# A change to a kernel

A Trainium2 kernel in Tile. Each change is traced through the code before it is run; then its result is given, and at the end why.

## The inputs

From the reference program:

~~~python
D_MODEL = 1024
BATCH = 1
SEQ = 256
DEPTH = 1
D_MIX = 2 * D_MODEL
D_SSD = D_MIX // 2
D_SC = D_MIX - D_SSD
SSD_HEADDIM = 64
SSD_HEADS = D_SSD // SSD_HEADDIM
SSD_GROUPS = 4
SSD_HPG = SSD_HEADS // SSD_GROUPS
SSD_STATE = 128
SSD_CONV = 4
D_XBC = D_SSD + 2 * SSD_GROUPS * SSD_STATE
CHUNK = 128
SC_GROUPS = 16
SC_CONV = 3
N_META = 16
META_PAD = CHUNK - N_META
IN_COLS = D_SSD + D_XBC + SSD_HEADS + 3 * D_SC
N_EXPERT_GROUPS = 4
EXPERTS_PER_GROUP = 4
N_EXPERTS = N_EXPERT_GROUPS * EXPERTS_PER_GROUP
TOP_K = 2
D_EXPERT = 512
EPS = 1e-6
kernel_name = "hymba_ssd_shortconv_hier_moe_block"
_drawn_inputs = setup_inputs
def setup_inputs(seed: int = 0) -> dict:
    key = jax.random.key(seed)
    ks = jax.random.split(key, 24)
    f32 = jnp.float32
    nrm = lambda k, shp, s: (jax.random.normal(k, shp, f32) * s)
    dt0 = jnp.exp(jax.random.uniform(ks[6], (DEPTH, SSD_HEADS), f32, np.log(1e-3), np.log(1e-1)))
    return {
        "x": jax.random.normal(ks[0], (BATCH, SEQ, D_MODEL), f32),
        "meta_tokens": nrm(ks[1], (N_META, D_MODEL), 1.0),
        "norm_mix": 1.0 + nrm(ks[2], (DEPTH, D_MODEL), 0.02),
        "w_in": nrm(ks[3], (DEPTH, D_MODEL, IN_COLS), D_MODEL ** -0.5),
        "ssd_conv_w": nrm(ks[4], (DEPTH, SSD_CONV, D_XBC), SSD_CONV ** -0.5),
        "ssd_conv_b": nrm(ks[5], (DEPTH, D_XBC), 0.02),
        "dt_bias": dt0 + jnp.log(-jnp.expm1(-dt0)),
        "A_log": jnp.log(jax.random.uniform(ks[7], (DEPTH, SSD_HEADS), f32, 1.0, 16.0)),
        "D_skip": 1.0 + nrm(ks[8], (DEPTH, SSD_HEADS), 0.1),
        "ssd_norm": 1.0 + nrm(ks[9], (DEPTH, D_SSD), 0.02),
        "sc_conv_w": nrm(ks[10], (DEPTH, SC_CONV, D_SC), SC_CONV ** -0.5),
        "sc_norm": 1.0 + nrm(ks[11], (DEPTH, D_SC), 0.02),
        "w_out": nrm(ks[12], (DEPTH, D_MIX, D_MODEL), D_MIX ** -0.5),
        "norm_ffn": 1.0 + nrm(ks[13], (DEPTH, D_MODEL), 0.02),
        "router_group_w": nrm(ks[14], (DEPTH, D_MODEL, N_EXPERT_GROUPS), D_MODEL ** -0.5),
        "router_group_b": nrm(ks[15], (DEPTH, N_EXPERT_GROUPS), 0.01),
        "router_expert_w": nrm(ks[16], (DEPTH, D_MODEL, N_EXPERTS), D_MODEL ** -0.5),
        "router_expert_b": nrm(ks[17], (DEPTH, N_EXPERTS), 0.01),
        "expert_w_gate": nrm(ks[18], (DEPTH, N_EXPERTS, D_MODEL, D_EXPERT), D_MODEL ** -0.5),
        "expert_w_up": nrm(ks[19], (DEPTH, N_EXPERTS, D_MODEL, D_EXPERT), D_MODEL ** -0.5),
        "expert_w_down": nrm(ks[20], (DEPTH, N_EXPERTS, D_EXPERT, D_MODEL), D_EXPERT ** -0.5),
        "norm_final": 1.0 + nrm(ks[21], (D_MODEL,), 0.02),
    }
def setup_inputs(seed=0):
    import zlib
    import numpy as np
    out = dict(_drawn_inputs(seed))
    spreads = {}
    factors = {'ssd_conv_b': 2.734,
     'ssd_norm': 2.791,
     'sc_norm': 4.348,
     'norm_ffn': 3.066,
     'router_group_b': 64.0,
     'router_expert_b': 6.744,
     'norm_final': 7.586}
    for name, (base, spread) in spreads.items():
        noise = np.random.default_rng([zlib.crc32(name.encode()), seed]).standard_normal(out[name].shape)
        drawn = base * np.exp(spread * noise) if base else spread * noise
        out[name] = __import__('jax').numpy.asarray(drawn.astype(out[name].dtype))
    for name, factor in factors.items():
        out[name] = (out[name] * factor).astype(out[name].dtype)
    return out
~~~

## The kernel

This version passes the check below. Parts that the changes do not touch are left out, as marked.

~~~python
import concourse.bass as bass
import concourse.tile as tile
from concourse import mybir
from concourse._compat import with_exitstack
from contextlib import ExitStack, nullcontext
F32 = mybir.dt.float32
F32R = mybir.dt.float32r
BF = mybir.dt.bfloat16
I32 = mybir.dt.int32
AF = mybir.ActivationFunctionType
OP = mybir.AluOpType
AX = mybir.AxisListType
PSUM = bass.MemoryType.PSUM
DRAM = bass.MemoryType.DRAM
L, NM, S, D = 272, 16, 256, 1024
# ... lines 16 to 22 stand in the diff
    return bass.AP(tensor=ap.tensor, offset=ap.offset + offset, ap=dims)
@with_exitstack
def body(ctx, tc, x, meta_tokens, norm_mix, w_in, ssd_conv_w, ssd_conv_b, dt_bias, A_log, D_skip,
         ssd_norm, sc_conv_w, sc_norm, w_out, norm_ffn, router_group_w, router_group_b,
# ... lines 27 to 29 left out
    V, A, G, T = nc.vector, nc.scalar, nc.gpsimd, nc.tensor
    ctx.enter_context(tc.manual_schedule())
    cp = ctx.enter_context(tc.tile_pool(name="consts", bufs=1))
    ps = ctx.enter_context(tc.tile_pool(name="psum", bufs=2, space=PSUM))
    dr = ctx.enter_context(tc.tile_pool(name="dram", bufs=1, space=DRAM))
    ring = ctx.enter_context(tc.tile_pool(name="ring", bufs=RING))
    def dump(name, ap):
        if dbg is not None and name in dbg:
            nc.sync.dma_start(dbg[name], ap)
    def slot(name, pool=None):
        return (pool or ring).tile([128, 2048], F32, name=name, tag="S")
    def bank(tag, name):
        return ps.tile([128, 512], F32, name=name, tag=tag, bufs=2)
    acc = [[ps.tile([128, 512], F32, name="acc%d%d" % (b, n), bufs=1) for n in range(2)] for b in range(2)]
    CH = [("B", 2048), ("C", 2560), ("xs0", 1024), ("xs1", 1536), ("z0", 0), ("z1", 512),
          ("c0", 4112), ("h0", 5136), ("b0", 3088), ("c1", 4624), ("h1", 5648), ("b1", 3600)]
    NIN = 2 * len(CH)
    NW = NIN + 8
    stream, home = {}, {}
    nload = [0, 0]
    def load(n, pool=None):
        for j in range(nload[0], min(nload[0] + n, NW + 96)):
            nload[0] += 1
            if pool is None:
                nload[1] += 1
            home[j] = pool
            w = slot("w%d" % j, pool)
            if j < NIN:
                w = w.rearrange("p (k c) -> p k c", k=KT)
                q = 2 if j == 0 else 1
                for i in range(q):
                    nc.sync.dma_start(w[:, :, i * (256 // q):(i + 1) * (256 // q)],
                                      raw(w_in, CH[j // 2][1] + 256 * (j % 2) + i * (256 // q),
                                          [[6160, 128], [128 * 6160, KT], [1, 256 // q]]))
            elif j < NW:
                w = w.rearrange("p (k c) -> p k c", k=2)
                nc.sync.dma_start(w, raw(w_out, (j - NIN) * 256 * D, [[D, 128], [128 * D, 2], [1, D]]))
            else:
                pair, r = divmod(j - NW, 12)
                kind, q = divmod(r, 4)
                src = (expert_w_gate, expert_w_up, expert_w_down)[kind]
                w = w.rearrange("p (s c) -> p s c", s=2)
                for c in range(0, 1024, 512 if j == NW + 95 else 1024):
                    n = 512 if j == NW + 95 else 1024
                    nc.sync.dma_start(w[:, :, c:c + n], raw(src, 2 * pair * D * 512 + 1024 * q + c,
                                                            [[4096, 128], [D * 512, 2], [1, n]]))
            stream[j] = w
    idt = cp.tile([128, 128], F32, name="idt")
    eps = cp.tile([128, 1], F32, name="eps")
    sl = cp.tile([128, CAP], F32, name="sl")
    gf = cp.tile([128, KT], F32, name="gf")
    rk = cp.tile([128, 2, NE], F32, name="rk")
    comb = cp.tile([128, 2, NE], F32, name="comb")
    G.iota(sl, pattern=[[1, CAP]], base=-1024, channel_multiplier=0, allow_small_or_imprecise_dtypes=True)
    fcol = cp.tile([128, KT], F32, name="fcol")
    lg = cp.tile([128, 2, 20], F32, name="lg")
    cnt = cp.tile([128, 2, 5, 4], F32, name="cnt")
    selg = cp.tile([128, 2, 4], F32, name="selg")
    eu = ExitStack()
    up = eu.enter_context(tc.tile_pool(name="upool", bufs=1, side="right"))
    es = ExitStack()
    bp = es.enter_context(tc.tile_pool(name="bconsts", bufs=1))
    wk = es.enter_context(tc.tile_pool(name="bwork", bufs=2))
    def small(name, cols=L):
        return wk.tile([128, L], F32, name=name, tag="s", bufs=3)[:, :cols]
    v = {}
    xt = slot("xt").rearrange("p (b d) -> p b d", b=2)
    sA = slot("sA")
    gmix, mt = sA[:, 0:1024], sA[:NM, 1024:2048]
    st = slot("sB")
    pr, jp, half, half2 = (st[:, 128 * i:128 * i + 128] for i in range(4))
    selr = st[:, 512:768].rearrange("p (a c) -> p a c", a=2)
    wdt = st[:, 768:896].rearrange("p (k c) -> p k c", k=KT)
    wdp = st[:, 1024:2048].rearrange("p (k c) -> p k c", k=KT)
    sC = slot("sC")
# ... lines 105 to 112 stand in the diff
    nc.sync.dma_start(xt[:, 1, :], raw(x, 128 * D, [[D, 128], [1, D]]))
    nc.sync.dma_start(wdt, raw(w_in, 3072, [[6160, 128], [128 * 6160, KT], [1, 16]]))
    load(1)
    dtb = bp.tile([16, 1], F32, name="dtb")
    nc.sync.dma_start(dtb, raw(dt_bias, 0, [[1, 16], [1, 1]]))
    row = lambda p, n: raw(p, 0, [[128, n], [1, 128]])
# ... lines 119 to 125 stand in the diff
    nc.sync.dma_start(dsk, raw(D_skip, 0, [[1, 2], [2, 8]]))
    nc.sync.dma_start(gf, raw(norm_ffn, 0, [[KT, 128], [1, KT]]))
    nc.sync.dma_start(fcol, raw(norm_final, 0, [[KT, 128], [1, KT]]))
    nc.sync.dma_start(wgr, raw(router_group_w, 0, [[4, 128], [512, KT], [1, 4]]))
    nc.sync.dma_start(wer, raw(router_expert_w, 0, [[16, 128], [2048, KT], [1, 16]]))
    rbias = bp.tile([128, 20], F32, name="rbias")
    nc.sync.dma_start(rbias[:, 0:4], raw(router_group_b, 0, [[0, 128], [1, 4]]))
    nc.sync.dma_start(rbias[:, 4:20], raw(router_expert_b, 0, [[0, 128], [1, 16]]))
    V.memset(eps, EPS)
    warm = bp.tile([128, 1], F32, name="warm")
    A.activation(warm, eps, AF.Sqrt)
    G.iota(jp, pattern=[[1, 128]], base=0, channel_multiplier=-1, allow_small_or_imprecise_dtypes=True)
    G.iota(half[:2], pattern=[[1, 128]], base=64, channel_multiplier=-64, allow_small_or_imprecise_dtypes=True)
    G.iota(mask[:, 0:256], pattern=[[1, 256]], base=16, channel_multiplier=-1, allow_small_or_imprecise_dtypes=True)
    G.iota(mask[:, 256:400], pattern=[[1, 144]], base=0, channel_multiplier=-1, allow_small_or_imprecise_dtypes=True)
    lowm = bp.tile([128, 4, 4], F32, name="lowm")
    G.iota(lowm, pattern=[[1, 4], [-1, 4]], base=0, channel_multiplier=0, allow_small_or_imprecise_dtypes=True)
# ... lines 143 to 151 stand in the diff
    V.memset(mean[:, 1], 0.0)
    V.memset(mean[0:64, 1, 0:16], 1.0 / 64)
    V.memset(mean[64:128, 1, 16:32], 1.0 / 64)
    V.tensor_scalar(idt, jp, 0.0, None, op0=OP.is_equal)
    V.tensor_scalar(upper, jp, 0.0, None, op0=OP.is_ge)
    V.tensor_scalar(nupper, jp, 0.0, -1.0, op0=OP.is_ge, op1=OP.mult)
    V.tensor_scalar(below, jp, 0.0, None, op0=OP.is_lt)
    sup = bp.tile([128, 128], BF, name="sup")
    V.tensor_scalar(sup, jp, 0.0, None, op0=OP.is_gt)
    uh = up.tile([128, KT, L], F32R, name="uh")
    ul = up.tile([128, KT, L], F32R, name="ul")
    rows_of = {0: (xt[:, 0], 128, NM), 1: (xt[:, 1], 128, NM + 128), 2: (mt, NM, 0)}
    un, rr = {}, {}
    un01 = slot("un")
# ... lines 166 to 174 stand in the diff
        src, rows, _ = rows_of[b]
        V.reciprocal(rr[b][:rows], rr[b][:rows])
        V.scalar_tensor_tensor(un[b][:rows], src, rr[b][:rows], gmix[:rows], op0=OP.mult, op1=OP.mult)
    def x_part(b):
        for n in range(2):
            T.matmul(acc[b][n], idt, xt[:, b, 512 * n:512 * (n + 1)], start=True, stop=False, skip_group_check=True)
    def u_turn(b):
        _, rows, t0 = rows_of[b]
        ps_ = []
        for q in range(2):
            p = bank(("pj", "m")[q], "up").rearrange("p (k t) -> p k t", k=4)[:, :, :rows]
            for i in range(4):
                k = 4 * q + i
                T.transpose(p[:, i], un[b][:rows, k * 128:(k + 1) * 128], idt[:rows, :rows])
            ps_.append(p)
        for q, p in enumerate(ps_):
            A.activation(uh[:, 4 * q:4 * q + 4, t0:t0 + rows], p, AF.Copy)
        return ps_
    def u_low(b, ps_):
        _, rows, t0 = rows_of[b]
        for q, p in enumerate(ps_):
            V.tensor_tensor(ul[:, 4 * q:4 * q + 4, t0:t0 + rows], p,
                            uh[:, 4 * q:4 * q + 4, t0:t0 + rows].bitcast(F32), op=OP.subtract)
# ... lines 198 to 201 left out
    NU = len(units)
    units += [("o", NIN + k // 2, k, 0) for k in range(16)]
    at = {(u[0], u[2]): i for i, u in enumerate(units)}
    parts = {}
    def split_hi(i):
        if i >= len(units) or i in parts:
# ... lines 208 to 213 left out
        f = slot("f%d" % i).bitcast(F32R)
        h, l = f[:, 0:1024], f[:, 1024:2048]
        if name != "o":
            h, l = (t.rearrange("p (k c) -> p k c", k=KT) for t in (h, l))
# ... lines 218 to 227 stand in the diff
        name, j, c, _ = units[i]
        src, h, l = parts[i][:3]
        (G if on_pool(name, c) else V).tensor_tensor(l, src, h.bitcast(F32), op=OP.subtract)
        if name == "o":
            yh, yl = parts[i][3:]
            V.tensor_tensor(yl, yt(c), yh.bitcast(F32), op=OP.subtract)
    def project(i):
        name, j, c, t0 = units[i]
        _, wh, wl = parts.pop(i)
        p = bank("pj", "p_%s_%d" % (name, c))[:, :L - t0]
        n = 0
        for st_, mv in ((wh, uh), (wh, ul), (wl, uh)):
            for k in range(KT):
                T.matmul(p, st_[:, k, :], mv[:, k, t0:], start=(n == 0), stop=(n == 3 * KT - 1))
                n += 1
        return p
    def out_product(i, b, ns=(0, 1)):
        wh, wl, yh, yl = parts[i][1:]
        for st_, mv in ((yh, wh), (yl, wh), (yh, wl)):
            for n in ns:
                T.matmul(acc[b][n], st_[:, 128 * b:128 * (b + 1)], mv[:, 512 * n:512 * (n + 1)],
                         start=False, stop=False, skip_group_check=True)
# ... lines 250 to 258 stand in the diff
        for b in range(2):
            T.transpose(tp[:, 16 * b:16 * b + 16], araw[:, 128 * b:128 * (b + 1)], idt[:16, :16])
        T.transpose(tp[:16, 32:48], araw[:, 256:272], idt[:16, :16])
# ... lines 262 to 264 left out
        V.scalar_tensor_tensor(ab, at_, -1.0, at_, op0=OP.mult, op1=OP.max)
        A.activation(ee, ab, AF.Exp, scale=-1.0)
    def dt_softplus(n):
        hp = ab
        if n == 0:
            V.tensor_scalar(s2, ee, 2.0, None, op0=OP.add)
            V.reciprocal(s2, s2)
            V.tensor_mul(s2, s2, ee)
            V.tensor_mul(zz, s2, s2)
            V.tensor_scalar(hp, zz, 1.0 / 17, None, op0=OP.mult)
        else:
# ... lines 276 to 287 stand in the diff
        T.matmul(kp[:, 32:48], nupper, dA[:, 1], start=True, stop=True)
        T.matmul(kp[:16, 48:64], nones, dA[:, 1], start=True, stop=False)
        T.matmul(kp[:16, 48:64], nupper[:16, :16], dA[:16, 2], start=False, stop=True)
        T.matmul(kp[:16, 256:368], dA[:, 0], upper[:, 16:128], start=True, stop=True)
        T.matmul(kp[:16, 368:496], dA[:, 1], upper, start=True, stop=True)
        T.matmul(kp[:16, 496:512], dA[:, 1], ones, start=True, stop=False)
        T.matmul(kp[:16, 496:512], dA[:16, 2], upper[:16, :16], start=False, stop=True)
        aT = wk.tile([128, 512], F32, name="r", tag="r")[:16, :S]
# ... lines 296 to 298 left out
        adr = dr.tile([16, S], F32, name="adr")
        nc.sync.dma_start(adr, aT)
        for a in range(2):
            v["abc", a] = slot("abc%d" % a).rearrange("p (h q) -> p h q", h=8)
            nc.sync.dma_start(v["abc", a], raw(adr, 8 * S * a, [[0, 128], [S, 8], [1, S]]))
        dump("dtt", dtt)
        dump("aT", aT)
    dcol = bp.tile([128, 8], F32, name="dcol")
    col = bp.tile([128, 128], F32, name="col")
    sel = bp.tile([128, 2, 128], F32R, name="sel")
    wr = bp.tile([128, KT, 32], F32, name="wr")
    four = bp.tile([128, 32], F32, name="four")
# ... lines 311 to 321 left out
        V.tensor_scalar(mask, mask, 0.0, None, op0=OP.is_ge)
    def columns2():
        V.tensor_scalar(half2[:2], half[:2], 64.0, None, op0=OP.is_ge)
        V.tensor_scalar(half[:2], half[:2], 128.0, None, op0=OP.is_lt)
# ... lines 326 to 330 left out
    def columns5():
        V.tensor_reduce(four, idt.rearrange("p (a c) -> p c a", a=4), axis=AX.X, op=OP.add)
        V.tensor_copy(selr[:, 0], four[:, 0:1].to_broadcast([128, 128]))
        V.tensor_copy(selr[:, 1, 0:64], four[:, 0:1].to_broadcast([128, 64]))
        V.tensor_copy(selr[:, 1, 64:128], four[:, 16:17].to_broadcast([128, 64]))
        V.tensor_copy(sel, selr)
    def columns3():
        V.tensor_tensor(wr[:, :, 0:4], wgr, gfr[:, :, None].to_broadcast([128, KT, 4]), op=OP.mult)
        V.tensor_tensor(wr[:, :, 4:20], wer, gfr[:, :, None].to_broadcast([128, KT, 16]), op=OP.mult)
        V.memset(wr[:, :, 20:32], 0.0)
        V.tensor_scalar(lowm, lowm, 0.0, 2e-38, op0=OP.is_le, op1=OP.mult)
    def xs_(t):
        return v["xs", t // 4][:, t % 4]
    def yt(t, n=1):
        y = v["y", t // 8]
        return y[:, t % 8] if n == 1 else y[:, t % 8:t % 8 + n]
    def cb_part(g):
        Ct, cbm = v["Ct"], v["cbm"]
        p = bank("m", "cbp")
        T.matmul(p[:, 0:256], Bt[:, g, 0:128], Ct[:, g], start=True, stop=True)
        T.matmul(p[:, 256:400], Bt[:, g, 128:256], Ct[:, g, 112:256], start=True, stop=True)
        T.matmul(p[:16, 400:416], Bt[:, g, 256:272], Ct[:, g, 240:256], start=True, stop=True)
# ... lines 353 to 358 stand in the diff
        T.transpose(p[:16, 2], xs_(t)[:, 256:272], idt)
        f = slice(128 * t, 128 * (t + 1))
        V.tensor_tensor(v["xdt"][:, 0:2, f].rearrange("p b (h d) -> p b h d", h=2),
                        p[:, 0:2].rearrange("p b (h d) -> p b h d", h=2),
                        dtt[:, 0:2, 2 * t:2 * t + 2][:, :, :, None].to_broadcast([128, 2, 2, 64]), op=OP.mult)
        V.tensor_tensor(v["xdt2"][:, f].rearrange("p (h d) -> p h d", h=2),
                        p[:16, 2].rearrange("p (h d) -> p h d", h=2),
                        dtt[:16, 2, 2 * t:2 * t + 2][:, :, None].to_broadcast([16, 2, 64]), op=OP.mult)
    def decay2():
        seg2 = v["seg2"]
        for a in range(2):
            V.tensor_tensor(seg2[:, 8 * a:8 * a + 8], v["abc", a][:16, :, 240:256],
                            kk[:16, 48 + 8 * a:56 + 8 * a][:, :, None].to_broadcast([16, 8, 16]), op=OP.add)
        V.tensor_scalar(seg2, seg2, 0.0, None, op0=OP.min)
        A.activation(seg2, seg2, AF.Exp)
    def decay(g):
        seg = v["seg", g % 2]
        for i in range(4):
            h = 4 * g + i
            a = v["abc", h // 8][:, h % 8]
            V.tensor_scalar(seg[:, i, 0:112], a[:, 0:112], kk[:, h:h + 1], 0.0, op0=OP.add, op1=OP.min)
            V.tensor_scalar(seg[:, i, 112:256], a[:, 112:256], kk[:, 16 + h:17 + h], 0.0, op0=OP.add, op1=OP.min)
            V.tensor_scalar(seg[:, i, 256:400], a[:, 112:256], kk[:, 32 + h:33 + h], 0.0, op0=OP.add, op1=OP.min)
    def decay_exp(g):
        A.activation(v["seg", g % 2], v["seg", g % 2], AF.Exp)
    def decay_cb(g):
        seg, seg2, cbm = v["seg", g % 2], v["seg2"], v["cbm"]
        V.tensor_tensor(seg, seg, cbm[:, g, 0:400][:, None, :].to_broadcast([128, 4, 400]), op=OP.mult)
        V.tensor_tensor(seg2[:, 4 * g:4 * g + 4], seg2[:, 4 * g:4 * g + 4],
                        cbm[:16, g, 400:416][:, None, :].to_broadcast([16, 4, 16]), op=OP.mult)
    def y_part(g):
        seg, seg2, xdt, xdt2 = v["seg", g % 2], v["seg2"], v["xdt"], v["xdt2"]
        yp = bank("m", "yp").rearrange("p (t q) -> p t q", t=2)
        for tt in range(2):
            t = 2 * g + tt
            for w in range(3):
                for hf in range(2):
# ... lines 396 to 401 left out
                    elif w == 1:
                        T.matmul(o[:, 112:256], xdt[:, 1, f], seg[:, i, 256:400], start=False, stop=False,
                                 tile_position=tpos)
                    else:
                        T.matmul(o[:, 240:256], xdt2[:, f], seg2[:, 4 * g + i], start=False, stop=True,
                                 tile_position=tpos)
# ... lines 408 to 418 left out
    def sums(key, t, n, kind):
        q = bank("m", "nq")[:, :S]
        for i in range(4):
            for a in range(n):
                T.matmul(q[32 * i:32 * i + 32], mean[:, kind], v["ysq", t // 8][:, t % 8 + n * i + a], start=(a == 0), stop=(a == n - 1),
                         tile_position=(0, 32 * i))
        r = small("nr", S)
        A.activation(r, q, AF.Sqrt, bias=eps)
# ... lines 427 to 429 left out
        V.tensor_tensor(rl, r, rh.bitcast(F32), op=OP.subtract)
        rr[key] = (rh, rl)
    def scaled(key, t, n, kind, i, gcol):
        q = bank("m", "nb")[:, :S]
        rows = slice(32 * i, 32 * i + 32)
# ... lines 435 to 481 left out
    B, C, X0, Z = at["B", 0], at["C", 0], at["xs0", 0], at["z0", 0]
# ... lines 483 to 496 left out
    before(Z + 1, 0, decay2)
    for g in range(4):
        s_ = Z + 1 + 3 * g
# ... lines 500 to 503 left out
    before(Z + 13, 0, z_silu)
    before(Z + 14, 0, y_gate, 0)
    before(Z + 15, 0, y_gate, 1)
    before(Z + 16, 0, squares, 0, 4)
    before(Z + 17, 0, squares, 4, 4)
    before(Z + 18, 0, sums, "ssd", 0, 2, 0)
    for i in range(4):
        before(Z + 20 + i, 0, scaled, "ssd", 0, 2, 0, i, gssd)
    before("c1", 2, sums, 0, 8, 1, 1)
    for i in range(4):
        before(at["h1", i], 0, scaled, 0, 8, 1, 1, i, gsc)
    before("o", 2, sums, 1, 12, 1, 1)
    for i in range(4):
        before("o", 4 + i, scaled, 1, 12, 1, 1, i, gsc[:, 4:8])
    END = len(units)
# ... lines 519 to 525 stand in the diff
    def hold(i):
        for first_, _, *a in HELD:
            if first_ == i and a:
                w = slot("h%d" % len(v))
                v[a[0]] = w if len(a) == 1 else w[:, 0:a[1] * a[2]].rearrange("p (a b) -> p a b", a=a[1])
        if i == C:
            v["Ct"] = v["CX"][:, 0:1024].rearrange("p (g t) -> p g t", g=4)
            v["xdt2"] = v["CX"][:16, 1024:2048]
# ... lines 534 to 539 stand in the diff
        load(max(0, min(left(k) for k in range(i + 1, END + 1)) - nload[1]))
    u_rstd(2)
    u_rstd(0)
# ... lines 543 to 598 left out
    ss = bp.tile([128, 2, 2], F32, name="ssh")
    rs = bp.tile([128, 2], F32, name="rsh")
# ... lines 601 to 612 left out
    def h_rstd(b):
# ... lines 614 to 616 left out
        A.activation(hh[:, b], hh[:, b], AF.Copy, scale=rs[:, b:b + 1])
    def logits(b, q):
        if q == 0:
            lp[b] = bank("pj", "lp")
        for i in range(4):
            T.matmul(lp[b][32 * i:32 * i + 32, 0:128], wr[:, 4 * q + i], hT[b, q][:, 128 * i:128 * i + 128],
                     start=(q == 0), stop=(q == 1), tile_position=(0, 32 * i))
# ... lines 624 to 626 left out
    def logits_sum(b):
        T.matmul(rp[:, 32 * b:32 * b + 32], part[b], four, start=True, stop=True)
        V.scalar_tensor_tensor(lg[:, b], rp[:, 32 * b:32 * b + 20], rs[:, b:b + 1], rbias, op0=OP.mult, op1=OP.add)
    def places(b):
        l5 = lg[:, b].rearrange("p (s i) -> p s i", i=4)
        gt = small("gt", 80).rearrange("p (s i j) -> p s i j", i=4, j=4)
        V.tensor_tensor(gt, l5[:, :, None, :].to_broadcast([128, 5, 4, 4]),
                        l5[:, :, :, None].to_broadcast([128, 5, 4, 4]), op=OP.subtract)
        V.tensor_tensor(gt, gt, lowm[:, None].to_broadcast([128, 5, 4, 4]), op=OP.is_ge)
        V.tensor_reduce(cnt[:, b], gt, axis=AX.X, op=OP.add)
        V.scalar_tensor_tensor(mem[:, b].rearrange("p (g i) -> p g i", g=4), cnt[:, b, 1:5], 1.5,
                               cnt[:, b, 0][:, :, None].to_broadcast([128, 4, 4]), op0=OP.is_lt, op1=OP.is_gt)
    def ranks(b):
        p = rp[:, 64 + 16 * b:80 + 16 * b]
        T.matmul(p, sup, mem[:, b], start=True, stop=(b == 0))
        if b:
            T.matmul(p, onesb, mem[:, 0], start=False, stop=True)
        V.scalar_tensor_tensor(rk[:, b], mem[:, b], -1024.0, p, op0=OP.mult, op1=OP.add)
# ... lines 645 to 681 stand in the diff
            T.matmul(wp[:, 0:128], idt, idt, start=True, stop=True)
    for i in last:
        out_product(i, 0)
# ... lines 685 to 692 left out
    for i in last[:2]:
        out_product(i, 1, (1,))
        load(1)
    for q in range(2):
        logits(0, q)
    logits_part(0)
# ... lines 699 to 705 stand in the diff
    wp = bank("m", "wp")
    busy(2)
    h_turn(1, 1)
    ranks(0)
# ... lines 710 to 731 stand in the diff
    dump("hh", hh)
    def refill(n):
# ... lines 734 to 767 stand in the diff
    def scatter(b, n, PT, Y, stop=False):
        for part in Y:
            T.matmul(acc[b][n], PT[:, 128 * b:128 * (b + 1)], part, start=False,
                     stop=stop and part is Y[-1], skip_group_check=True)
    def fin_part(q):
        p = bank("pj", "fp")
        for i in range(4):
            T.matmul(p[:, 128 * i:128 * i + 128], on1, dg[:, 4 * q + i], start=True, stop=True)
        V.tensor_copy(fin.rearrange("p (m k) -> p k m", k=KT)[:, 4 * q:4 * q + 4],
# ... lines 777 to 792 stand in the diff
    for b in range(2):
        A.activation(hparts[2][b], rem[b], AF.Copy)
    def gather3(P, X, q):
        p = bank("pj", "xp").rearrange("p (k t) -> p k t", k=4)
        for i in range(4):
            for j in range(3):
# ... lines 799 to 806 stand in the diff
        for i in range(n):
            free.append(home[done[0]])
            done[0] += 1
        refill(n)
    def over():
        with tc.For_i(0, NE // 2, 1) as iv:
            w = []
            for kind, src in enumerate((expert_w_gate, expert_w_up, expert_w_down)):
                for q in range(4):
                    wt = slot("over%d%d" % (kind, q), free[len(w)]).rearrange("p (s c) -> p s c", s=2)
                    for e in range(2):
                        a = src[0, bass.ds(iv * 2 + e, 1)].rearrange("e a b -> (e a b)").rearrange("(p m) -> p m", p=128)
# ... lines 819 to 838 stand in the diff
                    for k in range(KT):
                        half_product(g, Xo.rearrange("p k t -> p (k t)"), w[4 * kind + k // 2], k,
                                     slice(k % 2 * 512, k % 2 * 512 + 512), k == 0, k == KT - 1)
                    if kind == 0:
# ... lines 843 to 860 stand in the diff
        last = pair == 7
        Xf = X.rearrange("p k t -> p (k t)")
        for kind in range(2):
            g = bank("pj", "gu")
            for k in range(KT):
                half_product(g, Xf, w_of(pair, kind, k // 2), k, slice(k % 2 * 512, k % 2 * 512 + 512), k == 0,
                             k == KT - 1)
                if k % 2:
                    used(1)
# ... lines 870 to 904 stand in the diff
        ys = [bank("m", "yd") for n in range(2)]
        for k in range(4):
            w = w_of(pair, 2, k)
            for n in range(2):
                half_product(ys[n], hd, w, k, slice(512 * n, 512 * n + 512), k == 0, k == 3)
# ... lines 910 to 925 stand in the diff
        scatter(b, 0, PT, Y[:1])
    for b in range(2):
        scatter(b, 0, PT, Y[1:], True)
        scatter(b, 1, PT.bitcast(F32), [Y1], True)
    def norm_part(b, c0, w):
        c = slice(c0, c0 + w)
        V.scalar_tensor_tensor(oo[:, b, c], acc[b][c0 // 512][:, c0 % 512:c0 % 512 + w], s3[:, b:b + 1], fin[:, c],
                               op0=OP.mult, op1=OP.mult)
        (nc.sync, A)[c0 // 512].dma_start(raw(out, b * 128 * D + c0, [[D, 128], [1, w]]), oo[:, b, c])
    def squares_of(b, n):
        A.activation(oo[:, b, 512 * n:512 * n + 512], acc[b][n], AF.Square, accum_out=s4[:, b, n:n + 1])
    def root(b):
        A.activation(s3[:, b:b + 1], s4[:, b, 1:2], AF.Sqrt, bias=s4[:, b, 0:1], scale=1.0 / D)
    def first_sum(b):
        V.tensor_scalar(s4[:, b, 0:1], s4[:, b, 0:1], 1.0 / D, EPS, op0=OP.mult, op1=OP.add)
# ... lines 941 to 944 left out
    V.reciprocal(s3[:, 0:1], s3[:, 0:1])
# ... lines 946 to 952 left out
    V.reciprocal(s3[:, 1:2], s3[:, 1:2])
# ... lines 954 to 973 left out
~~~

## The check

Each version is built for the chip and then run in the instruction-level simulator with its race detector on. The run must end, and the outputs must be finite and agree with the reference within bounds. A version can fail by a data race, a semaphore race, a deadlock, NaN or inf, wrong values, a read of memory that it has not written, or a refusal by the build. The simulator fills memory that was never written with NaN and refuses most reads of bytes that still belong to an earlier tile. Tile gives a tile its slot at its first write; tiles of one tag take their slots in the order in which the code first writes them, while other ready work may be reordered; a deadlock over slots is found when the kernel is built. The race detector takes semaphore waits and drains, with what follows from them, as order. Queue order serves between TensorE's matmuls and transposes, except in the row-tile case below; on another engine it does not order a compute instruction's write after an earlier compute instruction's read, whatever the distance. It also counts as data races, when nothing orders them, two engines on one PSUM bank and 32-partition quadrant, reads included; two matmuls from different row tiles of one tiling mode into one bank and quadrant; and two Pool instructions in which different Q7 cores both read or both write the same 16 partitions, the cores being counted from each operand's start partition. A wait on an engine's compute instruction covers its earlier compute instructions. Most reads of SBUF or PSUM bytes last written under another tensor's name are refused, padding included.

## Change 1, to the kernel above

~~~diff
--- before.py
+++ after.py
@@ -16,7 +16,7 @@
 KT = 8
 NE, CAP = 16, 64
 EPS = 1e-6
-RING, RING2 = 21, 2
+RING, RING2 = 21, 3
 def on_pool(name, c):
     return name not in ("o", "dt") and c % 2 == (name != "c1")
 def raw(ap, offset, dims):
@@ -105,8 +105,8 @@
     Bt = sC[:, 0:1088].rearrange("p (g t) -> p g t", g=4)
     mask = sC[:, 1088:1488]
     upper, nupper, below = (sC[:, 1488 + 128 * i:1616 + 128 * i] for i in range(3))
-    wgr = bp.tile([128, KT, 4], F32, name="wgr")
-    wer = bp.tile([128, KT, 16], F32, name="wer")
+    wer = st[:, 896:1024].rearrange("p (k c) -> p k c", k=KT)
+    wgr = sC[:, 1872:1904].rearrange("p (k c) -> p k c", k=KT)
     nc.sync.dma_start(mt, meta_tokens)
     nc.sync.dma_start(xt[:, 0, :], raw(x, 0, [[D, 128], [1, D]]))
     nc.sync.dma_start(gmix, raw(norm_mix, 0, [[0, 128], [1, D]]))
@@ -119,7 +119,8 @@
     for p, a, n in ((ssd_conv_b, 0, 16), (ssd_conv_w, 16, 64), (sc_conv_w, 80, 24), (ssd_norm, 104, 8),
                     (sc_norm, 112, 8), (norm_ffn, 120, 8)):
         nc.sync.dma_start(pr[a:a + n, :], row(p, n))
-    alog = bp.tile([128, 16], F32, name="alog")
+    alog, ea, ones, nones = (sC[:, 1904 + 16 * i:1920 + 16 * i] for i in range(4))
+    norms = bp.tile([128, 6], F32, name="norms")
     nc.sync.dma_start(alog, raw(A_log, 0, [[0, 128], [1, 16]]))
     load(5)
     dsk = bp.tile([2, 8], F32, name="dsk")
@@ -143,9 +144,7 @@
     G.memset(wdp, 0.0)
     onesb = bp.tile([128, 128], BF, name="onesb")
     V.memset(onesb, 1.0)
-    ones = bp.tile([128, 16], F32, name="ones")
     V.memset(ones, 1.0)
-    nones = bp.tile([128, 16], F32, name="nones")
     V.memset(nones, -1.0)
     mean = bp.tile([128, 2, 32], F32, name="mean")
     V.memset(mean[:, 0], 1.0 / 256)
@@ -166,9 +165,9 @@
     def u_rstd(b):
         src, rows, _ = rows_of[b]
         un[b] = mt if b == 2 else un01[:, 1024 * b:1024 * b + 1024]
-        ss = bp.tile([128, 1], F32, name="ss%d" % b)
+        ss = norms[:, b:b + 1]
         A.activation((un01[:, 1024:2048] if b == 2 else un[b])[:rows], src, AF.Square, accum_out=ss[:rows])
-        r = bp.tile([128, 1], F32, name="rs%d" % b)
+        r = norms[:, 3 + b:4 + b]
         A.activation(r[:rows], ss[:rows], AF.Sqrt, bias=eps[:rows], scale=1.0 / D)
         rr[b] = r
     def u_scale(b):
@@ -218,10 +217,8 @@
         A.activation(h, src, AF.Copy)
         parts[i] = [src, h, l]
         if name == "o":
-            yh = wk.tile([128, S], F32R, name="yh", tag="yh", bufs=3)
-            yl = wk.tile([128, S], F32R, name="yl", tag="yl", bufs=3)
-            A.activation(yh, yt(c), AF.Copy)
-            parts[i] += [yh, yl]
+            parts[i] += [v["yp"][:, 2 * (c % 4) + a].bitcast(F32R) for a in range(2)]
+            A.activation(parts[i][3], yt(c), AF.Copy)
     def split_lo(i):
         if i >= len(units):
             return
@@ -250,9 +247,6 @@
     araw = sA[:16, 0:L]
     tm = sA[:, 288:528]
     at_, ab, ee, s2, zz = (tm[:, 48 * i:48 * i + 48] for i in range(5))
-    ea = bp.tile([128, 16], F32, name="ea")
-    dtt = bp.tile([128, 3, 16], F32, name="dtt")
-    dA = bp.tile([128, 3, 16], F32, name="dA")
     kk = bp.tile([128, 64], F32, name="kk")
     def dt_turn():
         tp = bank("m", "tp")
@@ -276,12 +270,13 @@
             for c in ((15, 13, 11, 9), (7, 5, 3))[n - 1]:
                 V.scalar_tensor_tensor(hp, hp, 1.0 / c, zz, op0=OP.add, op1=OP.mult)
     def dt_last():
-        hp = ab
+        hp, dtt, dA = ab, v["dtt"], v["dA"]
         V.scalar_tensor_tensor(hp, hp, 1.0, s2, op0=OP.add, op1=OP.mult)
         V.tensor_scalar(at_, at_, 0.0, None, op0=OP.max)
         V.scalar_tensor_tensor(dtt.rearrange("p b h -> p (b h)"), hp, 2.0, at_, op0=OP.mult, op1=OP.add)
         V.scalar_tensor_tensor(dA, dtt, -1.0, ea[:, None, :].to_broadcast([128, 3, 16]), op0=OP.mult, op1=OP.mult)
     def dt_sums():
+        dtt, dA = v["dtt"], v["dA"]
         kp = bank("m", "kp")
         T.matmul(kp[:, 0:16], nupper, dA[:, 0], start=True, stop=True)
         T.matmul(kp[:, 16:32], below, dA[:, 0], start=True, stop=True)
@@ -353,6 +348,7 @@
         V.tensor_mul(cbm[:, g, 0:400], p[:, 0:400], mask)
         V.tensor_mul(cbm[:16, g, 400:416], p[:16, 400:416], upper[:16, :16])
     def xdt_part(t):
+        dtt = v["dtt"]
         p = bank("m", "xT").rearrange("p (b f) -> p b f", b=4)
         for b in range(2):
             T.transpose(p[:, b], xs_(t)[:, 128 * b:128 * (b + 1)], idt)
@@ -519,7 +515,7 @@
     HELD = [(0, 0), (0, C + 4), (0, X0 + 3), (0, C + 6), (C, Z + 13, "CX"), (C + 3, Z + 13, "CB"), (C + 3, Z + 4),
             (C + 3, Z + 10), (X0, Z + 7, ("xs", 0), 4, L), (X0 + 4, Z + 13, ("xs", 1), 4, L),
             (X0 + 3, Z + 13, "xdt", 2, D), (Z, Z + 15, "zs", 8, S), (Z + 4, at["o", 7], ("y", 0), 8, S),
-            (at["h0", 0], at["o", 15], ("y", 1), 8, S), (Z + 1, Z + 13, ("seg", 0), 4, 400),
+            (at["h0", 0], at["o", 15], ("y", 1), 8, S), (NU - 2, END, "yp", 8, S), (Z + 1, Z + 13, ("seg", 0), 4, 400),
             (Z + 1, Z + 13, ("seg", 1), 4, 400), (Z + 16, Z + 18, ("ysq", 0), 8, S),
             (at["b0", 0], at["o", 2], ("ysq", 1), 8, S), (at["c0", 0], at["b0", 0], "cc0", 4, 258),
             (at["c1", 0], at["b1", 0], "cc1", 4, 258), (END, END)] + 3 * [(0, END)] + [(0, at["h1", 0]), (0, 0)]
@@ -534,6 +530,8 @@
         if i == C + 3:
             v["cbm"] = v["CB"][:, 0:1664].rearrange("p (g q) -> p g q", g=4)
             v["seg2"] = v["CB"][:16, 1664:1920].rearrange("p (h q) -> p h q", h=16)
+            v["dtt"], v["dA"] = (v["CB"][:, 1920 + 48 * a:1968 + 48 * a].rearrange("p (b h) -> p b h", b=3)
+                                 for a in range(2))
     def fill(i):
         used = lambda k: min((k + 1) // 2, NW)
         left = lambda k: RING - sum(h[0] <= k <= h[1] for h in HELD) + used(k)
@@ -645,37 +643,13 @@
     def pick(P, pair, b):
         V.tensor_tensor(P[:, b], sl[:, None].to_broadcast([128, 2, CAP]),
                         rk[:, b, 2 * pair:2 * pair + 2][:, :, None].to_broadcast([128, 2, CAP]), op=OP.is_equal)
-    def weights(pool):
-        l10 = lg.rearrange("p b (s i) -> p (b s) i", i=4)
-        mx = pool.tile([128, 10], F32, name="mx")
-        V.tensor_reduce(mx, l10, axis=AX.X, op=OP.max)
-        ex = pool.tile([128, 10, 4], F32, name="ex")
-        V.tensor_tensor(ex, l10, mx[:, :, None].to_broadcast([128, 10, 4]), op=OP.subtract)
-        A.activation(ex, ex, AF.Exp)
-        top = pool.tile([128, 2, 5, 4], F32, name="top")
-        V.tensor_scalar(top, cnt, 1.5, None, op0=OP.is_lt)
-        V.memset(top[:, :, 0], 1.0)
-        V.tensor_tensor(ex, ex, top.rearrange("p b s i -> p (b s) i"), op=OP.mult)
-        den = pool.tile([128, 2, 5], F32, name="den")
-        V.tensor_reduce(den.rearrange("p b s -> p (b s)"), ex, axis=AX.X, op=OP.add)
-        V.reciprocal(den, den)
-        V.tensor_tensor(ex, ex, den.rearrange("p b s -> p (b s)")[:, :, None].to_broadcast([128, 10, 4]),
-                        op=OP.mult)
-        V.tensor_scalar(selg, cnt[:, :, 0], 0.5, None, op0=OP.is_lt)
-        for b in range(2):
-            V.tensor_tensor(selg[:, b], selg[:, b], den[:, b, 0:1].to_broadcast([128, 4]), op=OP.mult)
-            V.tensor_tensor(comb[:, b].rearrange("p (g i) -> p g i", g=4), ex[:, 5 * b + 1:5 * b + 5],
-                            selg[:, b][:, :, None].to_broadcast([128, 4, 4]), op=OP.mult)
-    def gather(P, X, q, tag="m", b_=(0, 1), p=None):
+    def gather(P, q, tag="m", b_=(0, 1), p=None):
         if p is None:
             p = bank(tag, "xp").rearrange("p (k t) -> p k t", k=4)
         for b in b_:
             for i in range(4):
                 T.matmul(p[:, i], hh[:, b].rearrange("p (m k) -> p k m", k=KT)[:, 4 * q + i],
                          P[:, b].rearrange("p s c -> p (s c)"), start=(b == 0 and i == 0), stop=(b == 1), skip_group_check=True)
-        if 1 in b_:
-            V.tensor_tensor(X[:, 4 * q:4 * q + 4], p, gf[:, 4 * q:4 * q + 4][:, :, None].to_broadcast([128, 4, 128]),
-                            op=OP.mult)
         return p
     def busy(n):
         for i in range(n):
@@ -699,7 +673,7 @@
     h_turn(1, 0)
     logits_sum(0)
     out_product(last[2], 1, (1,))
-    load(1)
+    load(2)
     h_copy(1, 1)
     places(0)
     logits(1, 0)
@@ -710,22 +684,25 @@
     busy(3)
     logits(1, 1)
     busy(2)
-    P = cp.tile([128, 2, 2, CAP], F32, name="P", bufs=2)
+    P = bp.tile([128, 2, 2, CAP], F32, name="P")
     pick(P, 0, 0)
     logits_part(1)
     h_rstd(1)
     logits_sum(1)
-    xp = [gather(P, None, q, ("m", "pj")[q], (0,)) for q in range(2)]
+    xp = [gather(P, q, ("m", "pj")[q], (0,)) for q in range(2)]
     places(1)
     ranks(1)
     busy(0)
     pick(P, 0, 1)
+    A.activation(selg[:, 0, 0:1], eps, AF.Exp)
     for b in range(2):
         T.matmul(rp[0:1, 96:112], onesb[:, 0:1], mem[:, b], start=(b == 0), stop=(b == 1))
     most = cp.tile([1, 1], F32, name="most")
     mosti = cp.tile([1, 1], I32, name="mosti")
     V.tensor_reduce(most, rp[0:1, 96:112], axis=AX.X, op=OP.max)
     V.tensor_copy(mosti, most)
+    for q in range(2):
+        gather(P, q, None, (1,), xp[q])
     es.close()
     wk = ctx.enter_context(tc.tile_pool(name="dwork", bufs=1, reuse_waits="tile"))
     free = []
@@ -734,34 +711,61 @@
         for i in range(n):
             if nload[0] < NW + 96:
                 load(1, free.pop(0))
+    def weights():
+        l10 = lg.rearrange("p b (s i) -> p (b s) i", i=4)
+        tm = wk.tile([128, S], F32, name="tm", tag="PT")
+        mx, den = tm[:, 0:10], tm[:, 10:20].rearrange("p (b s) -> p b s", b=2)
+        ex = tm[:, 20:60].rearrange("p (s i) -> p s i", i=4)
+        top = tm[:, 60:100].rearrange("p (b s i) -> p b s i", b=2, i=4)
+        V.tensor_reduce(mx, l10, axis=AX.X, op=OP.max)
+        V.tensor_tensor(ex, l10, mx[:, :, None].to_broadcast([128, 10, 4]), op=OP.subtract)
+        A.activation(ex, ex, AF.Exp)
+        V.tensor_scalar(top, cnt, 1.5, None, op0=OP.is_lt)
+        V.memset(top[:, :, 0], 1.0)
+        V.tensor_tensor(ex, ex, top.rearrange("p b s i -> p (b s) i"), op=OP.mult)
+        V.tensor_reduce(den.rearrange("p b s -> p (b s)"), ex, axis=AX.X, op=OP.add)
+        V.reciprocal(den, den)
+        V.tensor_tensor(ex, ex, den.rearrange("p b s -> p (b s)")[:, :, None].to_broadcast([128, 10, 4]),
+                        op=OP.mult)
+        V.tensor_scalar(selg, cnt[:, :, 0], 0.5, None, op0=OP.is_lt)
+        for b in range(2):
+            V.tensor_tensor(selg[:, b], selg[:, b], den[:, b, 0:1].to_broadcast([128, 4]), op=OP.mult)
+            V.tensor_tensor(comb[:, b].rearrange("p (g i) -> p g i", g=4), ex[:, 5 * b + 1:5 * b + 5],
+                            selg[:, b][:, :, None].to_broadcast([128, 4, 4]), op=OP.mult)
+        for i in range(3):
+            V.tensor_copy(cparts[:, :, :, i], comb)
+            if i < 2:
+                V.tensor_tensor(comb, comb, cparts[:, :, :, i], op=OP.subtract)
+    cparts = wk.tile([128, 2, NE, 3], BF, name="cparts")
+    idb = idt.bitcast(BF).rearrange("p (c h) -> p c h", h=2)[:, :, 1]
     def back(P, cm):
         p = bank("m", "ptp")
         for b in range(2):
-            T.transpose(p[:, 128 * b:128 * (b + 1)], P[:, b].rearrange("p s c -> p (s c)"), idt)
+            T.matmul(p[:, 128 * b:128 * (b + 1)], P[:, b].rearrange("p s c -> p (s c)"), idb, start=True, stop=True)
         for s in range(2):
             for b in range(2):
-                T.matmul(p[64 * s:64 * s + 64, 256:257], P[:, b, s], cm[:, b, s:s + 1],
-                         start=(b == 0), stop=(b == 1), tile_position=(0, 64 * s))
-        PT = wk.tile([128, S], F32R, name="PT")
-        ws = wk.tile([128, 1], F32, name="ws")
+                T.matmul(p[64 * s:64 * s + 64, 256:259], P[:, b, s], cm[:, b, s], start=(b == 0), stop=(b == 1),
+                         tile_position=(0, 64 * s))
+        PT = wk.tile([128, S], F32R, name="PT", tag="PT")
+        ws = wk.tile([128, 1], F32, name="ws", tag="ws")
         A.activation(PT, p[:, 0:256], AF.Copy)
-        V.tensor_copy(ws, p[:, 256:257])
+        V.tensor_reduce(ws, p[:, 256:259], axis=AX.X, op=OP.add)
         return PT, ws
     def half_product(o, X, w, k, c, first_, last_):
         for s in range(2):
             T.matmul(o[64 * s:64 * s + 64], X[:, 128 * k + 64 * s:128 * k + 64 * s + 64], w[:, s, c],
                      start=first_, stop=last_, tile_position=(0, 64 * s))
-    def turned(hb):
+    def turned(hb, hd=None):
         hbk = hb.rearrange("p (m k) -> p k m", k=4)
         p = bank("m", "hbp")
         for k in range(4):
             T.transpose(p[:, 128 * k:128 * (k + 1)], hbk[:, k], idt)
-        hd = wk.tile([128, 512], F32, name="hd")
+        if hd is None:
+            hd = wk.tile([128, 512], F32, name="hd", tag="Yl")
         V.tensor_copy(hd, p)
         return hd
-    def weighed(y, ws, n):
-        Yh = wk.tile([128, 512], F32R, name="Yh", tag="Yh")
-        Yl = wk.tile([128, 512], F32R, name="Yl", tag="Yl")
+    def weighed(y, ws, Y=None):
+        Yh, Yl = Y or [wk.tile([128, 512], F32R, name=n, tag=n) for n in ("Yh", "Yl")]
         A.activation(Yh, y, AF.Copy, scale=ws)
         V.scalar_tensor_tensor(Yl, y, ws, Yh.bitcast(F32), op0=OP.mult, op1=OP.subtract)
         return Yh, Yl
@@ -777,16 +781,25 @@
                       p.rearrange("p (k m) -> p k m", k=4))
     def w_of(pair, kind, q):
         return stream[NW + 12 * pair + 4 * kind + q]
+    def rows(X, p, q):
+        V.tensor_tensor(X[:, 4 * q:4 * q + 4], p, gf[:, 4 * q:4 * q + 4][:, :, None].to_broadcast([128, 4, 128]),
+                        op=OP.mult)
     X = wk.tile([128, KT, 128], F32, name="X")
     for q in range(2):
-        gather(P, X, q, None, (1,), xp[q])
-    weights(wk)
+        rows(X, xp[q], q)
+    weights()
+    ws0 = wk.tile([128, 1], F32, name="ws", tag="ws")
+    P = wk.tile([128, 2, 2, CAP], BF, name="P", bufs=2)
+    for b in range(2):
+        pick(P, 0, b)
     h3 = wk.tile([128, 2, D], BF, name="h3")
     hb0, hb1 = (hh[:, b].bitcast(BF).rearrange("p (j d) -> p j d", j=2) for b in range(2))
     hparts = [[h3[:, 0], hb0[:, 0]], [h3[:, 1], hb0[:, 1]], [hb1[:, 0], hb1[:, 1]]]
     rem = [wk.tile([128, 512], F32R, name="rem", tag=t).bitcast(BF) for t in ("Yh", "Yl")]
     for b in range(2):
         A.activation(hparts[0][b], hh[:, b], AF.Copy)
+        if b == 0:
+            A.activation(ws0, eps, AF.Silu)
         V.tensor_tensor(hh[:, b], hh[:, b], hparts[0][b], op=OP.subtract)
         A.activation(hparts[1][b], hh[:, b], AF.Copy)
         V.tensor_tensor(rem[b], hh[:, b], hparts[1][b], op=OP.subtract)
@@ -799,8 +812,7 @@
                 for b in range(2):
                     T.matmul(p[:, i], hparts[j][b].rearrange("p (m k) -> p k m", k=KT)[:, 4 * q + i],
                              P[:, b].rearrange("p s c -> p (s c)"), start=(j == b == 0), stop=(j == 2 and b == 1))
-        V.tensor_tensor(X[:, 4 * q:4 * q + 4], p, gf[:, 4 * q:4 * q + 4][:, :, None].to_broadcast([128, 4, 128]),
-                        op=OP.mult)
+        rows(X, p, q)
     dump("comb", comb)
     done = [NW]
     def used(n):
@@ -819,20 +831,20 @@
                         nc.sync.dma_start(wt[:, e], a[:, 1024 * q:1024 * q + 1024])
                     w.append(wt)
             wo = slot("overh", free[12])
-            hbo, Po = wo[:, 0:512], wo[:, 512:768].rearrange("p (b s c) -> p b s c", b=2, s=2)
-            rkd = wk.tile([128, 2, 2], F32, name="rkd")
+            yo = slot("overy", free[13])
+            Yo = [yo[:, 512 * i:512 * i + 512].bitcast(F32R) for i in range(2)]
+            hbo, Po = wo[:, 0:512], wo[:, 512:640].bitcast(BF).rearrange("p (b s c) -> p b s c", b=2, s=2)
+            rkd = wo[:, 648:652].rearrange("p (b s) -> p b s", b=2)
             V.tensor_copy(rkd, rk[:, :, bass.ds(iv * 2, 2)])
-            cmd = wk.tile([128, 2, 2], F32, name="cmd")
-            V.tensor_copy(cmd, comb[:, :, bass.ds(iv * 2, 2)])
+            cmd = wo[:, 640:646].bitcast(BF).rearrange("p (b s i) -> p b s i", b=2, s=2)
+            V.tensor_copy(cmd, cparts[:, :, bass.ds(iv * 2, 2)])
             for r in range(1, S // CAP):
                 V.tensor_scalar(rkd, rkd, float(CAP), None, op0=OP.subtract)
-                Pbo = wk.tile([128, 2, 2, CAP], BF, name="Pb")
-                for t in (Po, Pbo):
-                    V.tensor_tensor(t, sl[:, None, None].to_broadcast([128, 2, 2, CAP]),
-                                    rkd[:, :, :, None].to_broadcast([128, 2, 2, CAP]), op=OP.is_equal)
+                V.tensor_tensor(Po, sl[:, None, None].to_broadcast([128, 2, 2, CAP]),
+                                rkd[:, :, :, None].to_broadcast([128, 2, 2, CAP]), op=OP.is_equal)
                 Xo = wk.tile([128, KT, 128], F32, name="X")
                 for q in range(2):
-                    gather3(Pbo, Xo, q)
+                    gather3(Po, Xo, q)
                 PTo, wso = back(Po, cmd)
                 for kind in range(2):
                     g = bank("pj", "gu")
@@ -843,18 +855,16 @@
                         A.activation(hbo, g, AF.Silu)
                     else:
                         V.tensor_mul(hbo, hbo, g)
-                hdo = turned(hbo)
+                hdo = turned(hbo, wo[:, 1024:1536])
                 for n in range(2):
                     y = bank("m", "yd")
                     for k in range(4):
                         half_product(y, hdo, w[8 + k], k, slice(512 * n, 512 * n + 512), k == 0, k == 3)
-                    Y = weighed(y, wso, n)
+                    weighed(y, wso, Yo)
                     for b in range(2):
-                        scatter(b, n, PTo, Y)
+                        scatter(b, n, PTo, Yo)
     rv = nc.values_load(mosti, min_val=0, max_val=S)
     left = {}
-    on1 = wk.tile([128, 128], F32, name="on1")
-    V.memset(on1, 1.0)
     s3 = wk.tile([128, 2], F32, name="s3")
     s4 = wk.tile([128, 2, 2], F32, name="s4")
     for pair in range(8):
@@ -870,35 +880,35 @@
                 for f in left.pop((kind, k), []):
                     f()
             if kind == 0:
-                hb = wk.tile([128, 512], F32, name="hb", tag="hb")
+                hb = wk.tile([128, 512], F32, name="hb", tag="Yh")
                 A.activation(hb, g, AF.Silu)
                 if last:
                     ff = slot("fin", free.pop(0))
                     dg, fin = ff[:, 0:1024].rearrange("p (k m) -> p k m", k=KT), ff[:, 1024:2048]
                     oo = slot("o", free.pop(0)).rearrange("p (b d) -> p b d", b=2)
+                    on1 = oo[:, 0, 0:128]
+                    V.memset(on1, 1.0)
                     V.tensor_tensor(dg, idt[:, None].to_broadcast([128, KT, 128]),
                                     fcol[:, :, None].to_broadcast([128, KT, 128]), op=OP.mult)
                 if not last:
-                    Pn = cp.tile([128, 2, 2, CAP], F32, name="P", bufs=2)
-                    Pb = wk.tile([128, 2, 2, CAP], BF, name="Pb")
+                    Pn = wk.tile([128, 2, 2, CAP], BF, name="P", bufs=2)
                     for b in range(2):
                         pick(Pn, pair + 1, b)
-                        pick(Pb, pair + 1, b)
             else:
                 V.tensor_mul(hb, hb, g)
         if last:
             with tc.If(rv > CAP):
                 over()
             A.activation(s3[:, 0:1], eps, AF.Sqrt)
-        PT, ws = back(P, comb[:, :, 2 * pair:2 * pair + 2])
+        PT, ws = back(P, cparts[:, :, 2 * pair:2 * pair + 2])
         if not last:
             X = wk.tile([128, KT, 128], F32, name="X")
-            gather3(Pb, X, 0)
+            gather3(Pn, X, 0)
         else:
             fin_part(0)
         hd = turned(hb)
         if not last:
-            gather3(Pb, X, 1)
+            gather3(Pn, X, 1)
             P = Pn
         else:
             fin_part(1)
@@ -910,16 +920,17 @@
             used(1)
         if last:
             break
-        Y = weighed(ys[0], ws, 0)
+        Y = weighed(ys[0], ws)
         def rest(PT=PT, ws=ws, y=ys[1], Y=Y):
             for b in range(2):
                 scatter(b, 0, PT, Y)
-            return weighed(y, ws, 1)
+            return weighed(y, ws)
         keep = []
         left[0, 1] = [lambda f=rest, k=keep: k.append(f())]
         left[0, 3] = [lambda b=b, PT=PT, k=keep: scatter(b, 1, PT, k[0]) for b in range(2)]
-    Y = weighed(ys[0], ws, 0)
-    Y1 = wk.tile([128, 512], F32, name="Y1", tag="hb")
+    w = wk.tile([128, KT, 128], F32R, name="X").rearrange("p k t -> p (k t)")
+    Y1 = ff[:, 0:512]
+    Y = weighed(ys[0], ws, [wk.tile([128, 512], F32R, name="Yh", tag="Yh"), w[:, 512:1024]])
     A.activation(Y1[:, 0:256], ys[1][:, 0:256], AF.Copy, scale=ws)
     V.tensor_scalar(Y1[:, 256:512], ys[1][:, 256:512], ws, None, op0=OP.mult)
     for b in range(2):
~~~

### Trace

1. The hunks, in order.
- `RING2` goes from 2 to 3: one more slot of 8192 bytes.
- `wer` moves into slot `sB`; `wgr`, `alog`, `ea`, `ones`, `nones` move into `sC`; `ss` and `r` become columns of `norms`.
- `yh`, `yl` become views of a new held slot `yp`.
- `dtt`, `dA` become views of `CB`.
- `gather` loses its scaling to `rows`; `load(1)` becomes `load(2)`.
- The first `P` moves to `bp`; an Exp writes `selg`; the second `gather` moves before `es.close()`.
- `weights` uses tag `PT` and fills bf16 `cparts`; `back` uses bf16 matmuls with `idb`.
- `hd` takes tag `Yl`, `hb` takes tag `Yh`; `ws0` and a bf16 `P` are added.
- `over` keeps scratch in `wo` and `yo`.
- `on1` moves into `oo`, `Y1` into `ff`, the last `Yl` into tag `X`.

2. Do the new views overlap? In `sB`, `wdt` ends at 896, `wer` takes 896:1024 (8 × 16) and `wdp` starts at 1024. In `sC`, `below` ends at 1872, `wgr` takes 1872:1904 (8 × 4) and the four 16-column views take 1904:1968. In `CB`, `seg2` ends at 1920, `dtt` is 1920:1968 and `dA` is 1968:2016. All are disjoint. DMAs write `wer`, `wgr` and `alog`, and memsets write `ones` and `nones`. The write of `ea` is left out.

3. `norms`: `ss` is column b and `r` is column 3 + b. For b = 2 only 16 rows are written, and `u_scale` reads `rr[b][:rows]`. No unwritten row is read.

4. `dtt` and `dA` exist from `hold(C + 3)`. `dt_last` writes both whole before `dt_sums` reads them. `CB` is counted until Z + 13, as is `xdt`. The lines that place `dt_last` and `columns3` are left out.

5. `yp` is [128, 8, 256]. Unit c = 0 uses rows 0 and 1, c = 3 rows 6 and 7, c = 4 rows 0 and 1 again, c = 15 rows 6 and 7. Can unit c overwrite rows that unit c − 4 still needs? The old tags had `bufs=3`, and likely at most three units are live in code order. Four pairs cover that, and the ScalarE rewrite is a write after a TensorE read on one tile, which Tile guards with a semaphore.

6. Slot count. `HELD` counts `yp` to END, so `fill` loads one weight fewer. `out_product(last[2], 1, (1,))` is the last printed reader of `yp`, and `load(2)` follows it, taking that unit's slot and the slot of `yp`. With `RING2`, the count N of weights loaded ahead moves by −1 + 1 + 1 = +1. At the `If`, 92 weights are used, 96 − N refills have been popped and two more pops serve `ff` and `oo`, so `free` holds N − 6. The old `free[12]` required N ≥ 19; `free[13]` requires N ≥ 20, which the +1 supplies. The line that uses `RING2` is left out.

7. SBUF after `es.close()`, bytes per partition, tiles padded to 32.
- Rings: 24 × 8192 = 196608.
- `cp`: 512 + 32 + 256 + 32 + 128 + 128 + 32 + 160 + 160 + 32 + 32 + 32 = 1536.
- `dwork`: PT 1024, cparts 192, ws 32, Yh 2048, Yl 2048, X 4096, P 2 × 512, h3 4096, s3 32, s4 32 = 14624.
The total is 212768. The Trainium skill, "SBUF — State Buffer", gives about 208 KiB usable, which is 212992 bytes. The margin is 224 bytes on an approximate limit. Before `es.close()` the total cannot be formed. The printed savings are 6144 (`yh`, `yl`), 640, 256, 384, 160 and a net 1024 for `P`, 8608 in all, against 8192 added.

8. The moved `gather`. For b = 0, `start` is true only at i = 0. It clears the bank's bits, i = 1..3 overwrite, and b = 1 adds. `xp[q]` keeps its bank until `rows(X, xp[q], q)` reads it. The `rp` matmuls between them target a different live tile. The fp32 `P` has its last reader before `bp` closes, and pair 0's `back` reads the new bf16 `P`, written for both b by `pick`.

9. The warm-ups. The Exp writes `selg[:, 0, 0:1]`, later overwritten whole by `V.tensor_scalar(selg, ...)`, a tracked write after write. `ws0` is never read, so tag `ws` is free once the Silu ends. Both read only `eps`, which is memset.

10. `weights`. `mx` 0:10, `den` 10:20, `ex` 20:60 and `top` 60:100 are each written before they are read. The last reader of `tm` precedes the first `back`, so tag `PT` passes on. `cparts[..., 0..2]` are bf16(comb) and two remainders, about 24 bits together. `comb` is spoiled by the subtractions; both printed readers now take `cparts`.

11. `back`. 1.0 in fp32 is 0x3F800000. Its upper half, index 1 in little-endian order, is 0x3F80, bf16 1.0, so `idb` is an identity with step 2. `lhsT.T @ idb` gives the transposed `P` exactly, in fp32. The operand starts 2 bytes into a word, which is element-aligned. `cm[:, b, s]` is [128, 3]. Group s = 0 finishes before s = 1 starts, on other quadrants. The Trainium skill, "PSUM — Partial Sum Buffer", states that a starting matmul clears bits and leaves data, so columns 0:256 survive. Columns 256:259 are written on all 128 partitions before the reduce.

12. Tags `Yh` and `Yl`, one slot each: can a write wait on a later reader?
- Pair 0: `rem[0]` and `rem[1]` are read by the `hparts[2]` copies, then `hb` takes `Yh`. The transposes read `hb`, `hd` takes `Yl`, the down products read it, and `weighed(ys[0])` takes both.
- Pair 3: at (0, 1) the scatters read pair 2's first `Y` and the second `weighed` takes both slots. At (0, 3) those are scattered. `hb` is written after k = 7.
- Pair 7: `hb` stays live over the `If`. `over` passes `wo[:, 1024:1536]` and `Yo`, so it asks for neither tag. The final `Yh` follows `turned(hb)`.
Every reader stands before the next first write in code order, so no cycle forms. `Pn` for pair p + 1 takes the buffer of pair p − 1, last read by that pair's `back`.

13. `over`. `Po` is 128 words = 256 bf16 = 2 × 2 × 64. `cmd` is 6 words = 12 bf16 = 2 × 2 × 3. `rkd` is 648:652, `hbo` 0:512. None overlap, and each is written before use. The register-offset copy from `cparts` is SBUF to SBUF on VectorE.

14. The tail. `V.memset(on1, 1.0)` now first-writes `oo` in pair 7, in a slot popped from `free` whose weight is already consumed. `fin_part` reads `on1` and `dg` before `squares_of` overwrites `oo` and before `Y1` overwrites `ff[:, 0:512]`. `fin` lies at 1024:2048. Only `w[:, 512:1024]` of the last `X` tile is written, and only that half is read.

15. No printed line shows a fault. The thinnest points are the 224-byte SBUF margin of step 7 and the unprinted placements in steps 4 and 6. The riskiest new access is the rewrite of `yp` rows, closed by `2 * (c % 4) + a` against three live units. The version is expected to pass, with a refusal by the build as the most likely alternative.

Verdict before the run: it passes the check (chance of passing: 64 in 100).

### Result

The version passed the check.

## Why change 1 passed

A near version deadlocked:

~~~text
DeadlockException: Deadlock detected!
Tile Yh_4085 (needed by I-3915, BassTileConditionalBlock from kernel.py::895) is waiting for a slot of tag 'Yh' (without tag= or offset=, a tile's tag is its name) of pool 'dwork' (bufs=1); all of that tag's slots are held by hb_3891.
If the tiles on a line above must be live at the same time, raise bufs= for their tag or give some of them another tag.
  line 975, in kernel: with tile.TileContext(nc) as tc:
~~~

From that version to this one (the hunks that bear on the fault; 8 others are left out):

~~~diff
--- before.py
+++ after.py
@@ -756,15 +756,15 @@
             T.matmul(o[64 * s:64 * s + 64], X[:, 128 * k + 64 * s:128 * k + 64 * s + 64], w[:, s, c],
                      start=first_, stop=last_, tile_position=(0, 64 * s))
-    def turned(hb):
+    def turned(hb, hd=None):
         hbk = hb.rearrange("p (m k) -> p k m", k=4)
         p = bank("m", "hbp")
         for k in range(4):
             T.transpose(p[:, 128 * k:128 * (k + 1)], hbk[:, k], idt)
-        hd = wk.tile([128, 512], F32, name="hd", tag="Yl")
+        if hd is None:
+            hd = wk.tile([128, 512], F32, name="hd", tag="Yl")
         V.tensor_copy(hd, p)
         return hd
-    def weighed(y, ws, n):
-        Yh = wk.tile([128, 512], F32R, name="Yh", tag="Yh")
-        Yl = wk.tile([128, 512], F32R, name="Yl", tag="Yl")
+    def weighed(y, ws, Y=None):
+        Yh, Yl = Y or [wk.tile([128, 512], F32R, name=n, tag=n) for n in ("Yh", "Yl")]
         A.activation(Yh, y, AF.Copy, scale=ws)
         V.scalar_tensor_tensor(Yl, y, ws, Yh.bitcast(F32), op0=OP.mult, op1=OP.subtract)
@@ -829,4 +832,6 @@
                     w.append(wt)
             wo = slot("overh", free[12])
+            yo = slot("overy", free[13])
+            Yo = [yo[:, 512 * i:512 * i + 512].bitcast(F32R) for i in range(2)]
             hbo, Po = wo[:, 0:512], wo[:, 512:640].bitcast(BF).rearrange("p (b s c) -> p b s c", b=2, s=2)
             rkd = wo[:, 648:652].rearrange("p (b s) -> p b s", b=2)
@@ -851,12 +856,12 @@
                     else:
                         V.tensor_mul(hbo, hbo, g)
-                hdo = turned(hbo)
+                hdo = turned(hbo, wo[:, 1024:1536])
                 for n in range(2):
                     y = bank("m", "yd")
                     for k in range(4):
                         half_product(y, hdo, w[8 + k], k, slice(512 * n, 512 * n + 512), k == 0, k == 3)
-                    Y = weighed(y, wso, n)
+                    weighed(y, wso, Yo)
                     for b in range(2):
-                        scatter(b, n, PTo, Y)
+                        scatter(b, n, PTo, Yo)
     rv = nc.values_load(mosti, min_val=0, max_val=S)
     left = {}
~~~

The tightest place is tag `Yh` of `dwork`, which has one slot. The change gives `hb` that tag. In the last pair `A.activation(hb, g, AF.Silu)` writes `hb` before `with tc.If(rv > CAP): over()`, and `hd = turned(hb)` reads it after the block, so `hb` holds the slot throughout.

In the near version, `weighed` inside `over` still allocated a `Yh` tile. The message names the pair: `Yh_4085`, needed by the conditional block `I-3915`, waits for the slot held by `hb_3891`. The rule comes from the message: tiles of one tag that must be live together cannot outnumber `bufs`. The build found the deadlock, so no program existed. The original kernel made the same request inside `over` and was protected by `tag="hb"` on `hb`.

This version is kept right by `weighed(y, wso, Yo)`. `Yo` is two views of `yo = slot("overy", free[13])`, so `Y or [...]` allocates nothing.

`turned(hbo, wo[:, 1024:1536])` likely removes a second cycle (not run). With `hdo` on tag `Yl` and `weighed` still allocating a `Yl` tile, as in the near version, the n = 0 `weighed` would need that slot while the n = 1 products still read `hdo`.

The pass is a simulator result and settles nothing about the chip.

The trace in hindsight. Step 12 decided it: `hb` stays live over the `If`, and `over` takes neither `Yh` nor `Yl`. Step 10's "both printed readers" is false: `dump("comb", comb)` is a third, active only when `dbg` names it. Step 15 ranked the `yp` rewrite as riskiest, while the near run points to `Yh`. Step 12 did not check the tags `X`, `PT` and `ws`, which `over` still requests. Steps 2, 4, 6 and 7 rested on left-out lines, and step 5 on the old `bufs=3`. The sums 212768 and 8608 recount. The result settles that space sufficed and that `free[13]` exists.

To carry over. When a change merges pool tags to save SBUF, list the tiles that are written before a `tc.If` block and read after it. Check that the block's body, helpers included, allocates none of those tags beyond `bufs`.
